# A change to a kernel

A Trainium2 kernel in raw Bass. Each change is traced through the code before it is run; then its result is given, and at the end why.

## The inputs

From the reference program:

~~~python
D_MODEL = 1024
BATCH = 1
SEQ = 1024
DEPTH = 1
ATTN_HEADS = 8
ATTN_HEAD_DIM = 64
ATTN_V_DIM = 2 * ATTN_HEAD_DIM
ROPE_THETA = 500000.0
ROPE_DIM = ATTN_HEAD_DIM // 4
Q_BLOCK = 128
GMLP_WIDTH = D_MODEL
GMLP_GROUPS = 8
GMLP_GROUP_DIM = GMLP_WIDTH // GMLP_GROUPS
GMLP_CHUNK = 128
PEER_HEADS = 8
PEER_KEYS = 128
PEER_EXPERTS = PEER_KEYS * PEER_KEYS
PEER_TOPK = 16
PEER_QDIM = 256
PEER_HALF = PEER_QDIM // 2
PEER_TOKEN_BLOCK = 128
NORM_EPS = 1e-6
N_MOD = 6
Q_COLS = ATTN_HEADS * 2 * ATTN_HEAD_DIM
K_COLS = ATTN_HEADS * 2 * ATTN_HEAD_DIM
V_COLS = ATTN_HEADS * ATTN_V_DIM
Z_COLS = 2 * GMLP_WIDTH
GATE_COLS = 2 * D_MODEL
IN_COLS = Q_COLS + K_COLS + V_COLS + Z_COLS + GATE_COLS
SPLITS = [Q_COLS, Q_COLS + K_COLS, Q_COLS + K_COLS + V_COLS, Q_COLS + K_COLS + V_COLS + Z_COLS]
kernel_name = "hybrid_diffattn_gmlp_peer_encoder"
~~~

The reference program's inputs, by name, type and shape:

~~~text
x: float32 [1, 1024, 1024]
c: float32 [1, 1024]
positions: int32 [1, 1024]
w_ada: float32 [1, 1024, 6144]
b_ada: float32 [1, 6144]
g_pre_mix: float32 [1, 1024]
g_post_mix: float32 [1, 1024]
w_in: float32 [1, 1024, 7168]
lambda_q1: float32 [1, 64]
lambda_k1: float32 [1, 64]
lambda_q2: float32 [1, 64]
lambda_k2: float32 [1, 64]
g_subln: float32 [1, 128]
w_attn_branch: float32 [1, 1024, 1024]
gmlp_ln_g: float32 [1, 1024]
gmlp_ln_b: float32 [1, 1024]
w_spatial: float32 [1, 8, 128, 128]
b_spatial: float32 [1, 8, 128]
w_gmlp_branch: float32 [1, 1024, 1024]
w_out: float32 [1, 1024, 1024]
g_pre_ffn: float32 [1, 1024]
g_post_ffn: float32 [1, 1024]
w_peer_q: float32 [1, 1024, 2048]
peer_sub_keys: float32 [1, 8, 2, 128, 128]
peer_u: float32 [1, 16384, 1024]
peer_v: float32 [1, 16384, 1024]
~~~

## The kernel

This version passes the check below. Parts that the changes do not touch are left out, as marked.

~~~python
import math
from contextlib import ExitStack
import numpy as np
import concourse.bass as bass
from concourse import mybir
F32 = mybir.dt.float32
F32R = mybir.dt.float32r
F16 = mybir.dt.float16
I32 = mybir.dt.int32
U32 = mybir.dt.uint32
ALU = mybir.AluOpType
ACT = mybir.ActivationFunctionType
AXX = mybir.AxisListType.X
P = 128
T = 1024
D = 1024
KT = D // P
TB = T // P
HALF = 512
HEADS = 8
MAP_DIM = 64
TOPK = 16
SIDES = 2 * HEADS
KEYS = 128
NMOD = 6 * KT
EPS = 1e-6
LAMBDA_INIT = 0.8 - 0.6 * math.exp(-0.3 * 0)
SCALE = MAP_DIM ** -0.5
ROPE_DIM = MAP_DIM // 4
ROPE_THETA = 500000.0
LOWEST = -3.0e38
# ... lines 32 to 38 stand in the diff
        self.nc, self.a = nc, a
        self.ctx = ExitStack()
        self.stage_sems = []
    def sb(self, ctx, name, shape, dt=F32):
        return ctx.enter_context(self.nc.sbuf_tensor(name, shape, dt))
    def sem(self, name):
        self.stage_sems.append(self.nc.alloc_semaphore(name=name))
        return self.stage_sems[-1]
    def stage_end(self):
        self.nc.all_engine_barrier()
        self.nc.clear_and_free_semaphores(self.stage_sems)
        self.nc.all_engine_barrier()
        self.stage_sems = []
    def scratch(self, name, shape):
        return self.nc.dram_tensor(name, shape, F32, kind="Internal").ap()
    def build(self):
        nc = self.nc
        with self.ctx:
            c = self.ctx
            self.ident = self.sb(c, "ident", [P, P])
# ... lines 59 to 63 left out
            self.coef = self.sb(c, "coef", [P, 4 * KT])
            self.lam = self.sb(c, "lam", [P, 1])
            self.psum = c.enter_context(nc.psum_tensor("psum", [P, 8, HALF], F32))
            self.gate_scr = self.scratch("gate_scratch", [2 * KT, P, T])
            self.u_scr = self.scratch("gelu_u_scratch", [KT, P, T])
# ... lines 69 to 78 stand in the diff
                hi = self.sb(acts, "in_hi", [P, KT, T], F32R)
                lo = self.sb(acts, "in_lo", [P, KT, T], F32R)
                with ExitStack() as rope_scope:
                    self.cos = self.sb(rope_scope, "cos", [P, T])
                    self.sin = self.sb(rope_scope, "sin", [P, T])
                    self.rotate = self.sb(rope_scope, "rotate", [P, P])
                    with ExitStack() as s:
                        x = self.sb(s, "x", [P, KT, T])
                        self.conditioning(x)
                        self.rms_modulate("pre_mix", x, self.coef[:, 0:KT], self.mod[:, 0:KT], hi, lo)
                        self.stage_end()
                    self.attention(hi, lo)
                    self.stage_end()
                self.gmlp_and_gates(hi, lo)
                self.stage_end()
                with ExitStack() as mixing:
                    wide = self.sb(mixing, "mixed", [P, KT, T])
                    self.branches(wide, hi, lo)
                    self.stage_end()
                    total = self.sb(mixing, "out_total", [P, T])
                    self.out_projection(wide, hi, lo, total)
                    self.stage_end()
                    x1 = self.sb(mixing, "x1", [P, KT, T])
                    self.add_normed("mix", wide, self.coef[:, KT:2 * KT], self.a["xT"].rearrange("(k p) t -> p k t", p=P), x1,
                                    self.x1_scr.rearrange("k p t -> p k t"), total=total, squares_too=True)
                    self.rms_modulate("pre_ffn", x1, self.coef[:, 2 * KT:3 * KT], self.mod[:, 3 * KT:4 * KT], hi, lo, summed_before=True)
                    self.stage_end()
                lists = [far.enter_context(nc.sbuf_tensor(name, [P, NG, P], dt, side="right"))
# ... lines 107 to 116 stand in the diff
        nc, a = self.nc, self.a
        NBUF = 4
        NOW = 2 * KT
        x_loaded = self.sem("x_loaded")
# ... lines 121 to 129 left out
        with ExitStack() as s:
            ada = self.sb(s, "ada", [P, NBUF, 2, D])
            cb = self.sb(s, "cb", [P, D])
            junk = self.sb(s, "junk", [P, 2, D])
# ... lines 134 to 141 left out
            with nc.Block() as block:
                @block.sync
                def _(sp):
                    sp.dma_start(cb[:], a["c"].to_broadcast([P, D])).then_inc(small, 16)
                    sp.dma_start(self.ident[:], a["ident"]).then_inc(small, 16)
# ... lines 147 to 169 left out
                def _(dve):
# ... lines 171 to 178 left out
                    for i in range(2):
                        dve.tensor_tensor_reduce(out=junk[:, i, 0:MAP_DIM], in0=lams[:, 2 * i], in1=lams[:, 2 * i + 1],
                                                 scale=1.0, scalar=0.0, op0=ALU.mult, op1=ALU.add,
# ... lines 182 to 217 left out
        for half in range(2):
            last = pe.matmul(to[half], self.ones_head[:], diag[:, half * HALF:(half + 1) * HALF], start=True, stop=True)
        return last
    def mean_square(self, name, src, rstd, sq, total=None, summed_before=False):
        nc, ps = self.nc, self.psum
# ... lines 223 to 229 left out
        spread = self.sem(f"{name}_spread")
# ... lines 231 to 278 left out
    def square_means(self, pe, bank, squares, ones, first=0):
# ... lines 280 to 285 left out
    def rms_modulate(self, name, x, gain, shift, hi, lo, summed_before=False):
# ... lines 287 to 291 left out
        with ExitStack() as s:
# ... lines 293 to 295 left out
            with nc.Block() as block:
                @block.vector
                def _(dve):
                    def scale(k):
# ... lines 300 to 315 left out
    def product3(self, pe, out, w_hi, w_lo, x_hi, x_lo, start, stop):
        pe.matmul(out, w_hi, x_hi, start=start, stop=False)
        pe.matmul(out, w_hi, x_lo, start=False, stop=False)
        return pe.matmul(out, w_lo, x_hi, start=False, stop=stop)
    def projection(self, name, wt, first, x_hi, x_lo, tiles, act_out=None, dve_out=None, pe_after=None, dve_after=None, pool_program=None,
# ... lines 321 to 330 left out
        with ExitStack() as c:
# ... lines 332 to 346 left out
            with nc.Block() as block:
# ... lines 348 to 367 left out
                def _(act):
                    def split(j, s):
                        act.wait_ge(loaded[s], j * 8 + (16 - 8 * s))
                        act.wait_ge(product, j + 1)
                        act.activation(flat(w_hi, s), raw[:, s], ACT.Copy).then_inc(w_hi_done, 1)
# ... lines 373 to 393 left out
                def _(dve):
                    dve.sem_inc(w_split, 2)
                    def split(j, s):
                        dve.wait_ge(w_hi_done, j + 1)
                        dve.tensor_tensor(flat(w_lo, s), raw[:, s], flat(w_hi, s).bitcast(F32), ALU.subtract).then_inc(w_split, 1)
# ... lines 399 to 473 left out
    def attention(self, h_hi, h_lo):
        nc, w = self.nc, self.a["w_in"]
        ps = self.psum
# ... lines 477 to 480 left out
        KK, QQ, VV = range(3)
# ... lines 482 to 497 left out
        mixed = self.sem("att_mixed")
        a_turned = self.sem("att_a_turned")
        a_hi_done = self.sem("att_a_hi")
        a_split = self.sem("att_a_split")
# ... lines 502 to 504 left out
        with ExitStack() as c:
# ... lines 506 to 546 left out
            SPLITS = {0: (QQ, 0), 2: (VV, 0), 4: (KK, 1)}
# ... lines 548 to 813 left out
        nc, a, ps = self.nc, self.a, self.psum
# ... lines 815 to 823 left out
        dotted = self.sem("gates_dotted")
# ... lines 825 to 916 left out
    def spatial(self, zv, rstd, w, bias, tables):
        nc, a, ps = self.nc, self.a, self.psum
# ... lines 919 to 926 left out
        v_hi_done = self.sem("spatial_v_hi")
        v_split = self.sem("spatial_v_split")
        mixed = self.sem("spatial_mixed")
        biased = self.sem("spatial_biased")
        gated = self.sem("spatial_gated")
        u_loaded = [self.sem(f"spatial_u_loaded{s}") for s in range(2)]
# ... lines 933 to 936 left out
        with ExitStack() as c:
# ... lines 938 to 944 left out
            with nc.Block() as block:
# ... lines 946 to 1014 left out
                def _(pe):
# ... lines 1016 to 1024 left out
                    def mix(j, s):
                        pe.wait_ge(v_split, j + 1)
                        pe.wait_ge(biased, j + 1)
                        for k in range(TB):
                            cols = slice(k * P, (k + 1) * P)
# ... lines 1030 to 1051 left out
    def head_norm(self, o, hi, lo):
        nc, ps = self.nc, self.psum
# ... lines 1054 to 1060 left out
        spread = self.sem("head_spread")
# ... lines 1062 to 1116 left out
    def load_gates(self, gate, first, g_loaded, also=lambda pool, it, s: None):
# ... lines 1118 to 1125 left out
    def attention_branch(self, wide, x_hi, x_lo, sg_hi, sg_lo):
        g_loaded = [self.sem(f"attn_gate_loaded{i}") for i in range(2)]
# ... lines 1128 to 1153 left out
    def spatial_branch(self, wide, x_hi, x_lo, m_hi, m_lo):
        g_loaded = [self.sem(f"spat_gate_loaded{i}") for i in range(2)]
# ... lines 1156 to 1193 left out
    def add_normed(self, name, y, coef, base_dram, x1, dst_dram, total=None, squares_too=False):
        nc, ps = self.nc, self.psum
# ... lines 1196 to 1201 left out
        with ExitStack() as c:
# ... lines 1203 to 1209 left out
            with nc.Block() as block:
# ... lines 1211 to 1217 left out
                def _(dve):
                    def scale(k):
# ... lines 1220 to 1255 left out
    def token_rows(self, h2_hi, h2_lo):
        nc, ps = self.nc, self.psum
# ... lines 1258 to 1260 left out
        with ExitStack() as c:
            rows = self.sb(c, "h2_rows", [P, 2, D])
            to = [ps[:, 2 * s:2 * s + 2].rearrange("p b t -> p (b t)") for s in range(2)]
            with nc.Block() as block:
                @block.tensor
                def _(pe):
                    for g in range(NG):
                        if g >= 2:
                            pe.wait_ge(copied, g - 1)
                        tok = slice((ND + g) * P, (ND + g + 1) * P)
# ... lines 1271 to 1276 left out
                def _(act):
                    for g in range(NG):
# ... lines 1279 to 1281 left out
                        act.activation(rows[:, g % 2], to[g % 2], ACT.Copy).then_inc(copied, 1)
                        act.wait_ge(copied, g + 1)
                        act.dma_start(self.h2_scr[g], rows[:, g % 2]).then_inc(stored[g % 2], 16)
                    for s in range(2):
                        act.wait_ge(stored[s], 16 * (NG // 2))
    def side_tops(self, h2_hi, h2_lo, vals, idxs):
        nc, a, ps = self.nc, self.a, self.psum
# ... lines 1289 to 1297 left out
        with ExitStack() as c:
# ... lines 1299 to 1301 left out
            with nc.Block() as block:
# ... lines 1303 to 1306 left out
                def _(act):
                    act.wait_ge(keys_loaded, 16)
                    act.activation(k_hi[:], k_raw[:], ACT.Copy).then_inc(keys_hi_done, 1)
                @block.vector
                def _(dve):
                    dve.wait_ge(keys_hi_done, 1)
                    dve.tensor_tensor(k_lo[:], k_raw[:], k_hi[:].bitcast(F32), ALU.subtract).then_inc(keys_split, 1)
# ... lines 1314 to 1319 left out
            def act_out(act, j, s, acc, emptied):
                act.wait_ge(scored, j + 1)
                act.activation(q_hi[:, s], acc, ACT.Copy).then_inc(q_hi_done, 1)
            def dve_out(dve, j, s, acc, emptied):
                dve.wait_ge(q_hi_done, j + 1)
                dve.tensor_tensor(q_lo[:, s], acc, q_hi[:, s].bitcast(F32), ALU.subtract).then_inc(emptied, 1)
            def top(dve, j, s):
# ... lines 1327 to 1351 left out
                assert n[0] == NTOPS
            def pe_after(pe, j, s, emptied):
# ... lines 1354 to 1357 left out
                for b in range(TB):
                    q = slice(b * P, (b + 1) * P)
# ... lines 1360 to 1368 left out
            self.projection("rq", a["w_peer"], 0, h2_hi, h2_lo, SIDES, act_out=act_out, dve_out=dve_out,
                            pe_after=pe_after, dve_after=top)
    def up_and_lists(self, vals, idxs, h2_hi, h2_lo, expert_at, expert_of, weight_of, dots):
        nc, a, ps = self.nc, self.a, self.psum
        SEL = HEADS * TOPK
        GROUP, QUAD = 8, 4
# ... lines 1375 to 1384 stand in the diff
        exp_out = self.sem("sc_exp_out")
        chosen = self.sem("sc_chosen")
        turned = self.sem("sc_turned")
        listed = self.sem("sc_listed")
# ... lines 1389 to 1395 left out
        u_loaded = [self.sem(f"sc_u_loaded{s}") for s in range(2)]
        u_hi_done = self.sem("sc_u_hi")
        u_split = self.sem("sc_u_split")
        hidden = self.sem("sc_hidden")
        gelu_done = self.sem("sc_gelu")
        h_stored = [self.sem(f"sc_h_stored{s}") for s in range(2)]
        hid = [ps[:, s] for s in range(2)]
        U_RING = 4
        TAIL = C - LATE
        PER_CHUNK = EARLY_DOTS // TAIL
        EXP_AT, CHOSEN_AT, TURN_AT, LIST_AT = 4, 9, 11, 14
        rows_loaded = [self.sem(f"sc_rows_loaded{s}") for s in range(2)]
        u_got = [self.sem(f"sc_u_got{r}") for r in range(U_RING)]
        dotted = self.sem("sc_dotted")
        SPLITS = 4
        u_hi = [h2_hi[:, 2 * r:2 * r + 2, HALF:T] for r in range(SPLITS)]
        u_lo = [h2_lo[:, 2 * r:2 * r + 2, HALF:T] for r in range(SPLITS)]
        with ExitStack() as c:
# ... lines 1414 to 1432 left out
            u_raw = self.sb(c, "sc_u_raw", [P, 2, D])
            gelu = self.sb(c, "sc_gelu_t", [P, 2, HALF])
            rows = [w[:].rearrange("k s g n -> k (s g n)").bitcast(F32) for w in (away, second)]
            flat_cand = (cand[:].rearrange("p h a b -> p (h a b)"), cand2[:].rearrange("p h c -> p (h c)"))
            u_rows = [flat_cand[r // 2][:, r % 2 * D:(r % 2 + 1) * D] for r in range(U_RING)]
            with nc.Block() as block:
                @block.sync
                def _(sp):
                    dst = self.route_scr.rearrange("i j (b t) -> b j i t", t=P)
                    def load(j):
                        if j >= C:
                            return
                        if j >= 2:
                            sp.wait_ge(u_split, j - 1)
                        sp.dma_start(u_raw[:, j % 2], a["peer_uT"][j]).then_inc(u_loaded[j % 2], 16)
# ... lines 1448 to 1453 left out
                    for b in range(ND + 1):
                        if b == ND:
                            sp.wait_ge(onehots, ND * GROUPS)
                            sp.dma_start(rows[0], self.h2_scr[0]).then_inc(rows_loaded[0], 16)
                        if b:
                            sp.wait_ge(staged, QUADS * b)
                        if b == ND:
                            sp.dma_start(rows[1], self.h2_scr[1]).then_inc(rows_loaded[1], 16)
# ... lines 1462 to 1469 left out
                    for s in range(2):
                        sp.wait_ge(h_stored[s], 16 * (C // 2))
                @block.gpsimd
                def _(pool):
                    pool.iota(iota16[:], [[1, TOPK]], base=0, channel_multiplier=0, allow_small_or_imprecise_dtypes=True).then_inc(iotas, 1)
                    pool.iota(key_of[:], [[1, KEYS]], base=0, channel_multiplier=0, allow_small_or_imprecise_dtypes=True).then_inc(iotas, 1)
                    every_u = self.u_rows.rearrange("i j d -> (i j) d")
                    def fetch_u(n):
                        r = n % U_RING
                        if n >= U_RING:
                            pool.wait_ge(dotted, n - U_RING + 1)
                        pool.indirect_dma_start(u_rows[r], None, every_u,
                                                bass.IndirectOffsetOnAxis(ap=expert_at[:, n // P, n % P:n % P + 1], axis=0)).then_inc(u_got[r], 16)
                    for j in range(C):
                        s, r = j % 2, j % SPLITS
                        pool.wait_ge(u_hi_done, j + 1)
                        pool.tensor_tensor(u_lo[r], u_raw[:, s].rearrange("p (h n) -> p h n", h=2), u_hi[r].bitcast(F32), ALU.subtract).then_inc(u_split, 1)
                        if j >= LATE + SPLITS - 1:
                            if j == LATE + SPLITS - 1:
                                pool.wait_ge(listed, NG)
# ... lines 1490 to 1494 left out
                def _(dve):
# ... lines 1496 to 1502 left out
                    def routing(n, part):
# ... lines 1504 to 1560 left out
                        elif part == 9:
# ... lines 1562 to 1566 left out
                            to = weight if g < 0 else weight_of[:, g].rearrange("p (h k) -> p h k", k=TOPK)
# ... lines 1568 to 1605 left out
                    def dot(n):
# ... lines 1607 to 1609 left out
                        dve.wait_ge(u_got[r], 16 * (n // U_RING + 1))
                        dve.tensor_tensor_reduce(out=u_rows[r], in0=u_rows[r], in1=rows[g], scale=1.0, scalar=0.0,
                                                 op0=ALU.mult, op1=ALU.add, accum_out=dots[:, g, n % P:n % P + 1]).then_inc(dotted, 1)
# ... lines 1613 to 1617 left out
                    dve.wait_ge(listed, NG)
                    for n in range(EARLY_DOTS):
                        dot(n)
                    dve.wait_ge(dotted, EARLY_DOTS)
                @block.scalar
                def _(act):
                    def split(j):
                        s = j % 2
                        act.wait_ge(u_loaded[s], 16 * (j // 2 + 1))
                        act.activation(u_hi[j % SPLITS], u_raw[:, s].rearrange("p (h n) -> p h n", h=2), ACT.Copy).then_inc(u_hi_done, 1)
                    def chunk(j):
                        s = j % 2
                        act.wait_ge(hidden, j + 1)
                        if j >= 2:
                            act.wait_ge(h_stored[s], 16 * (j // 2))
                        act.activation(gelu[:, s], hid[s], ACT.Gelu_apprx_tanh).then_inc(gelu_done, 1)
                        act.wait_ge(gelu_done, j + 1)
                        act.dma_start(self.h_scr[j], gelu[:, s]).then_inc(h_stored[s], 16)
# ... lines 1636 to 1651 left out
                    for b in range(ND):
# ... lines 1653 to 1664 left out
                        for q in range(GROUPS):
                            for quad in (2 * q, 2 * q + 1):
                                act.wait_ge(matrices, b * QUADS + quad + 1)
                                act.activation(stage[:, :, quad * QUAD:(quad + 1) * QUAD].rearrange("j i t -> j t i"),
                                               ps[:, 4 + quad % 4].rearrange("j (t i) -> j t i", i=KEYS), ACT.Copy).then_inc(staged, 1)
# ... lines 1670 to 1680 left out
                def _(pe):
                    def piece(j, k):
                        s, r = j % 2, j % SPLITS
                        if k == 0:
                            pe.wait_ge(u_split, j + 1)
                            if j >= 2:
                                pe.wait_ge(gelu_done, j - 1)
                        part, cols = k // 4, slice((k % 4) * P, (k % 4 + 1) * P)
                        last = self.product3(pe, hid[s], u_hi[r][:, part, cols], u_lo[r][:, part, cols], h2_hi[:, k, 0:HALF], h2_lo[:, k, 0:HALF],
                                             k == 0, k == KT - 1)
                        if k == KT - 1:
                            last.then_inc(hidden, 1)
                    for b in range(ND):
                        for i in range(AHEAD):
                            for k in range(KT):
                                piece(b * PER_BLOCK + i, k)
# ... lines 1697 to 1699 left out
                        for i in range(3):
                            last = pe.transpose(ps[:, 4, i * P:(i + 1) * P], picks[:, i], self.ident[:])
                        last.then_inc(turned, 1)
                        for q in range(GROUPS):
                            for unit in range(UNITS * q, UNITS * (q + 1)):
                                piece(b * PER_BLOCK + AHEAD + unit // KT, unit % KT)
                            pe.wait_ge(onehots, b * GROUPS + q + 1)
                            s = q % 2
                            for half in range(2):
# ... lines 1709 to 1713 left out
                                for t in range(QUAD):
                                    to = ps[:, 4 + quad % 4, t * KEYS:(t + 1) * KEYS]
                                    tok = half * QUAD + t
                                    pe.matmul(to, second[:, s, tok], w_hi[:, s, tok], start=True, stop=False)
                                    last = pe.matmul(to, second[:, s, tok], w_lo[:, s, tok], start=False, stop=True)
                                last.then_inc(matrices, 1)
                            if q == TURN_AT:
                                pe.wait_ge(chosen, 2 * b + 2)
                                if b >= 2:
                                    pe.wait_ge(listed, b - 1)
                                pe.transpose(ps[:, 2 + b % 2, 0:P], picks[:, 0], self.ident[:]).then_inc(turned, 1)
# ... lines 1725 to 1742 stand in the diff
        a_hi_done = self.sem("ex_a_hi")
        a_split = self.sem("ex_a_split")
        v_hi_done = self.sem("ex_v_hi")
        v_split = self.sem("ex_v_split")
        summed = self.sem("ex_summed")
        added = self.sem("ex_added")
        zeroed = self.sem("ex_zeroed")
        dotted = self.sem("ex_dotted")
# ... lines 1751 to 1796 stand in the diff
                    every_u = self.u_rows.rearrange("i j d -> (i j) d")
                    def fetch_u(n):
# ... lines 1799 to 1804 stand in the diff
                        r = m % V_RING
                        if m >= V_RING:
                            pool.wait_ge(mixed, m - V_RING + 1)
                        for lane in range(LANES):
# ... lines 1809 to 1866 stand in the diff
                            to = y[:, n, 0:HALF]
                            dve.wait_ge(summed, pair * KT + n + 1)
                            dve.tensor_tensor(to, to, ps[:, n % 4], ALU.add).then_inc(added, 1)
                    def gates(b):
                        dve.wait_ge(curved, b + 1)
                        dve.tensor_tensor(curve[:], curve[:], weight_of[:, b], ALU.mult).then_inc(gated, 1)
                    for j in range(C):
                        s, ring = j % 2, j % 4
                        if j % SEG == 0:
                            gates(j // SEG)
# ... lines 1877 to 1883 stand in the diff
                        if j == 2:
                            dve.wait_ge(zeroed, 2)
                        if j >= 2:
                            add(j // 2 - 1, tiles[0:1])
# ... lines 1888 to 1898 stand in the diff
                            add(j // 2 - 1, tiles[2:3])
                        for n in next_dots[2:3]:
                            dot(n)
                        if j >= 2:
                            add(j // 2 - 1, tiles[3:4])
                        for n in next_dots[3:4]:
                            dot(n)
                    add(C // 2 - 1, range(KT))
                @block.tensor
                def _(pe):
# ... lines 1909 to 1940 stand in the diff
                        for n in range(KT):
                            d = slice(n * P, (n + 1) * P)
                            if pair or n >= 4:
# ... lines 1944 to 1957 stand in the diff
def _columns(v):
    return np.asarray(v).reshape(-1, P).T
def kernel(**inputs):
    import concourse.bacc as bacc
# ... lines 1962 to 1965 left out
    half = ROPE_DIM // 2
# ... lines 1967 to 1973 left out
    arrays = {
# ... lines 1975 to 1977 left out
        "w_adaT": x["w_ada"][0].T.reshape(NMOD, P, D).transpose(1, 0, 2),
# ... lines 1979 to 1982 left out
        "ident": np.eye(P, dtype=np.float32),
# ... lines 1984 to 2003 left out
~~~

## The check

Each version is built for the chip and then run in the instruction-level simulator with its race detector on. The run must end, and the outputs must be finite and agree with the reference within bounds. A version can fail by a data race, a semaphore race, a deadlock, NaN or inf, wrong values, a read of memory that it has not written, or a refusal by the build. The simulator fills memory that was never written with NaN and refuses most reads of bytes that still belong to an earlier tile. The race detector takes semaphore waits and drains, with what follows from them, as order. Queue order serves between TensorE's matmuls and transposes, except in the row-tile case below; on another engine it does not order a compute instruction's write after an earlier compute instruction's read, whatever the distance. It also counts as data races, when nothing orders them, two engines on one PSUM bank and 32-partition quadrant, reads included; two matmuls from different row tiles of one tiling mode into one bank and quadrant; and two Pool instructions in which different Q7 cores both read or both write the same 16 partitions, the cores being counted from each operand's start partition. A wait on an engine's compute instruction covers its earlier compute instructions. Most reads of SBUF or PSUM bytes last written under another tensor's name are refused, padding included.

## Change 1, to the kernel above

~~~diff
--- before.py
+++ after.py
@@ -32,7 +32,8 @@
 WEIGHT_SCALE = 2.0 ** 14
 ND = 4
 NG = TB - ND
-EARLY_DOTS = 144
+EARLY_DOTS = 160
+EARLY_UPS = 64
 Q0, K0, V0, ZU0, ZV0, GA0, GG0 = 0, 8, 16, 24, 32, 40, 48
 class Layer:
     def __init__(self, nc, a):
@@ -69,10 +70,11 @@
             self.o_scr = self.scratch("attention_scratch", [HEADS, P, T])
             self.sg_scr = self.scratch("spatial_scratch", [KT, P, T])
             self.x1_scr = self.scratch("residual_scratch", [KT, P, T])
-            self.h_scr = self.scratch("hidden_scratch", [KEYS, P, HALF])
+            self.h_scr = self.scratch("hidden_scratch", [EARLY_UPS, P, HALF])
             self.route_scr = self.scratch("route_scratch", [KEYS, P, HALF])
             self.h2_scr = self.scratch("token_rows_scratch", [NG, P, D])
             self.u_rows = self.scratch("u_rows_scratch", [KEYS, P, D])
+            self.y_scr = self.scratch("y_scratch", [NG - 1, P, KT, P])
             self.b_ada = self.sb(c, "b_ada", [P, NMOD])
             far = c.enter_context(ExitStack())
             with ExitStack() as acts:
@@ -107,10 +109,9 @@
                          for name, dt in (("expert_at", U32), ("expert_of", U32), ("weight_of", F32))]
                 lists.append(far.enter_context(nc.sbuf_tensor("dots", [P, 2, P], F32, side="right")))
                 self.route(hi, lo, lists)
-            y = self.sb(c, "y", [P, KT, T])
-            self.experts(y, *lists)
-            self.stage_end()
-            far.close()
+                y = far.enter_context(nc.sbuf_tensor("y", [P, KT, T], F32, side="right"))
+                self.experts(hi, lo, y, *lists)
+                self.stage_end()
             self.finish(y)
             self.stage_end()
     def conditioning(self, x):
@@ -1375,10 +1376,10 @@
         PIECES = 8
         GROUPS = P // GROUP
         QUADS = P // QUAD
-        PER_BLOCK = 20
+        PER_BLOCK = 8
         AHEAD = 6
         UNITS = KT * (PER_BLOCK - AHEAD) // GROUPS
-        C = KEYS
+        C = EARLY_UPS
         LATE = ND * PER_BLOCK
         chain = self.sem("sc_chain")
         exp_in = self.sem("sc_exp_in")
@@ -1725,18 +1726,44 @@
                     for j in range(LATE, C):
                         for k in range(KT):
                             piece(j, k)
-    def experts(self, y, expert_at, expert_of, weight_of, dots):
+    def experts(self, h2_hi, h2_lo, y, expert_at, expert_of, weight_of, dots):
         nc, a, ps = self.nc, self.a, self.psum
         C = KEYS
         SEG = C // NG
+        SPAN = SEG // 2
         DOTS = P // SEG
         DOT_CHUNKS = (NG * P - EARLY_DOTS) // DOTS
+        DOT_PAIRS = DOT_CHUNKS // 2
+        FUSED = C - EARLY_UPS
         LANES = 4
         U_RING, V_RING = 4, 2
+        chunk_of, up_at, up_of = [], [], {}
+        for pair in range(C // 2):
+            twice = (pair + 1) * (FUSED - DOT_PAIRS) // DOT_PAIRS > pair * (FUSED - DOT_PAIRS) // DOT_PAIRS
+            for i in range(2):
+                j = 2 * pair + i
+                if pair < DOT_PAIRS and (i == 1 or twice):
+                    up_of[j] = len(up_at)
+                    chunk_of.append(EARLY_UPS + len(up_at))
+                    up_at.append(j)
+                else:
+                    chunk_of.append(j - len(up_at))
+        assert len(up_at) == FUSED and sorted(chunk_of) == list(range(C))
+        h_loads = [0, 0]
+        h_count = []
+        for j in range(C):
+            h_loads[j % 2] += j not in up_of
+            h_count.append(h_loads[j % 2])
         g_loaded = [self.sem(f"ex_g_loaded{i}") for i in range(2)]
         h_loaded = [self.sem(f"ex_h_loaded{i}") for i in range(2)]
         v_loaded = [self.sem(f"ex_v_loaded{i}") for i in range(2)]
-        rows_loaded = [self.sem(f"ex_rows_loaded{i}") for i in range(2)]
+        u_loaded = self.sem("ex_u_loaded")
+        u_hi_done = self.sem("ex_u_hi")
+        u_split = self.sem("ex_u_split")
+        hidden = self.sem("ex_hidden")
+        gelu_done = self.sem("ex_gelu")
+        rows_loaded = self.sem("ex_rows_loaded")
+        next_rows_loaded = self.sem("ex_next_rows_loaded")
         u_got = [self.sem(f"ex_u_got{i}") for i in range(U_RING)]
         v_got = [self.sem(f"ex_v_got{i}") for i in range(V_RING)]
         weighted = self.sem("ex_weighted")
@@ -1751,46 +1778,71 @@
         curved = self.sem("ex_curved")
         gated = self.sem("ex_gated")
         gates_turned = self.sem("ex_gates_turned")
+        gates_held = self.sem("ex_gates_held")
         spaced = self.sem("ex_spaced")
         mixed = self.sem("ex_mixed")
         row_copied = self.sem("ex_row_copied")
         row_turned = self.sem("ex_row_turned")
         row_placed = self.sem("ex_row_placed")
+        y_stored = self.sem("ex_y_stored")
+        y_back = self.sem("ex_y_back")
         with ExitStack() as c:
-            v_raw = self.sb(c, "v_raw", [P, 2, D])
             v_hi = self.sb(c, "v_hi", [P, 4, D], F32R)
             v_lo = self.sb(c, "v_lo", [P, 4, D], F32R)
             g = self.sb(c, "g", [P, 2, HALF])
             h = self.sb(c, "h", [P, 2, HALF])
-            act_hi = self.sb(c, "act_hi", [P, 4, HALF], F32R)
-            act_lo = self.sb(c, "act_lo", [P, 4, HALF], F32R)
-            rows = self.sb(c, "ex_rows", [P, 2, D])
             u_rows = self.sb(c, "ex_u_rows", [P, U_RING, D])
             v_rows = self.sb(c, "ex_v_rows", [P, V_RING * LANES, D])
             curve = self.sb(c, "ex_curve", [P, P])
-            spread = self.sb(c, "ex_spread", [P, (P + 1) * 32])
+            gates_t = self.sb(c, "ex_gates_t", [P, P])
+            spread = self.sb(c, "ex_spread", [P, (LANES * SPAN + 1) * 32])
             row = self.sb(c, "ex_row", [P, D])
-            gate_t = ps[:, 6, 0:P]
+            u_hi = [h2_hi[:, 2 * r:2 * r + 2, HALF:T] for r in range(2)]
+            u_lo = [h2_lo[:, 2 * r:2 * r + 2, HALF:T] for r in range(2)]
+            act_hi = [h2_hi[:, 4 + r, HALF:T] for r in range(4)]
+            act_lo = [h2_lo[:, 4 + r, HALF:T] for r in range(4)]
+            rows = y[:, 0:2, HALF:T]
+            u_raw = y[:, 2:4, HALF:T]
+            v_raw = [y[:, 4 + 2 * s:6 + 2 * s, HALF:T] for s in range(2)]
+            halves = lambda w: w.rearrange("p (h n) -> p h n", h=2)
+            gate_ps = ps[:, 6, 0:P]
+            turn_ps = ps[:, 6]
+            hid = ps[:, 7]
             row_ps = ps[:, 4:6].rearrange("p b t -> p (b t)")
-            turn_ps = ps[:, 6:8].rearrange("p b t -> p (b t)")
             on = 31
             with nc.Block() as block:
                 @block.sync
                 def _(sp):
-                    for g2 in range(1, 3):
-                        sp.dma_start(rows[:, g2 % 2], self.h2_scr[g2]).then_inc(rows_loaded[g2 % 2], 16)
+                    def load_u(i):
+                        if i >= FUSED:
+                            return
+                        if i:
+                            sp.wait_ge(u_split, i)
+                        sp.dma_start(u_raw, a["peer_uT"][EARLY_UPS + i].rearrange("p (h n) -> p h n", h=2)).then_inc(u_loaded, 16)
+                    load_u(0)
+                    sp.dma_start(rows, self.h2_scr[1].rearrange("p (h n) -> p h n", h=2)).then_inc(rows_loaded, 16)
                     for j in range(C):
                         s = j % 2
-                        if j == SEG:
-                            sp.wait_ge(dotted, 2 * P - EARLY_DOTS)
-                            sp.dma_start(rows[:, 1], self.h2_scr[3]).then_inc(rows_loaded[1], 16)
                         if j >= 2:
                             sp.wait_ge(a_split, j - 1)
-                        sp.dma_start(g[:, s], self.route_scr[j]).then_inc(g_loaded[s], 16)
-                        sp.dma_start(h[:, s], self.h_scr[j]).then_inc(h_loaded[s], 16)
+                        sp.dma_start(g[:, s], self.route_scr[chunk_of[j]]).then_inc(g_loaded[s], 16)
+                        if j not in up_of:
+                            sp.dma_start(h[:, s], self.h_scr[chunk_of[j]]).then_inc(h_loaded[s], 16)
                         if j >= 2:
                             sp.wait_ge(v_split, j - 1)
-                        sp.dma_start(v_raw[:, s], a["peer_v"][j]).then_inc(v_loaded[s], 16)
+                        sp.dma_start(v_raw[s], a["peer_v"][chunk_of[j]].rearrange("p (h n) -> p h n", h=2)).then_inc(v_loaded[s], 16)
+                        if j == 0:
+                            load_u(1)
+                            load_u(2)
+                        if j - 2 in up_of:
+                            load_u(up_of[j - 2] + 3)
+                    sp.wait_ge(v_split, C)
+                    sp.wait_ge(u_split, FUSED)
+                    sp.wait_ge(dotted, NG * P - EARLY_DOTS)
+                    sp.wait_ge(y_stored, 16 * (NG - 1))
+                    for b in range(NG - 1):
+                        sp.dma_start(y[:, :, HALF + b * P:HALF + (b + 1) * P], self.y_scr[b]).then_inc(y_back, 16)
+                    sp.wait_ge(y_back, 16 * (NG - 1))
                 @block.gpsimd
                 def _(pool):
                     every_v = a["peer_v"].rearrange("i j d -> (i j) d")
@@ -1799,6 +1851,8 @@
                         r, i = n % U_RING, n - EARLY_DOTS
                         if i >= U_RING:
                             pool.wait_ge(dotted, i - U_RING + 1)
+                        if n % P == U_RING - 1 and n // P > 1:
+                            pool.dma_start(rows, self.h2_scr[n // P].rearrange("p (h n) -> p h n", h=2)).then_inc(next_rows_loaded, 16)
                         pool.indirect_dma_start(u_rows[:, r], None, every_u,
                                                 bass.IndirectOffsetOnAxis(ap=expert_at[:, n // P, n % P:n % P + 1], axis=0)).then_inc(u_got[r], 16)
                     def fetch_v(m):
@@ -1809,58 +1863,107 @@
                             t = lane * 32 + m % 32
                             pool.indirect_dma_start(v_rows[:, r * LANES + lane], None, every_v,
                                                     bass.IndirectOffsetOnAxis(ap=expert_of[:, m // 32, t:t + 1], axis=0)).then_inc(v_got[r], 16)
+                    def split_low(i):
+                        if i >= FUSED:
+                            return
+                        pool.wait_ge(u_hi_done, i + 1)
+                        pool.tensor_tensor(u_lo[i % 2], u_raw, u_hi[i % 2].bitcast(F32), ALU.subtract).then_inc(u_split, 1)
+                    for i in range(2):
+                        split_low(i)
                     for j in range(C):
+                        if j in up_of:
+                            split_low(up_of[j] + 2)
                         if j < DOT_CHUNKS:
                             for i in range(DOTS):
                                 fetch_u(EARLY_DOTS + j * DOTS + i)
                         fetch_v(j)
                 @block.scalar
                 def _(act):
+                    def split(i):
+                        if i >= FUSED:
+                            return
+                        act.wait_ge(u_loaded, 16 * (i + 1))
+                        if i >= 2:
+                            act.wait_ge(hidden, i - 1)
+                        act.activation(u_hi[i % 2], u_raw, ACT.Copy).then_inc(u_hi_done, 1)
+                    def bend(j):
+                        i = up_of[j]
+                        act.wait_ge(hidden, i + 1)
+                        if j >= 2:
+                            act.wait_ge(weighted, j - 1)
+                        act.activation(h[:, j % 2], hid, ACT.Gelu_apprx_tanh).then_inc(gelu_done, 1)
+                        split(i + 2)
                     def parts(j):
                         s, ring = j % 2, j % 4
                         if j >= 4:
                             act.wait_ge(summed, KT * (j // 2 - 1))
                         act.wait_ge(weighted, j + 1)
-                        act.activation(act_hi[:, ring], g[:, s], ACT.Copy).then_inc(a_hi_done, 1)
+                        act.activation(act_hi[ring], g[:, s], ACT.Copy).then_inc(a_hi_done, 1)
                         act.wait_ge(v_loaded[s], 16 * (j // 2 + 1))
-                        act.activation(v_hi[:, ring], v_raw[:, s], ACT.Copy).then_inc(v_hi_done, 1)
+                        act.activation(halves(v_hi[:, ring]), v_raw[s], ACT.Copy).then_inc(v_hi_done, 1)
                     def row_out(b):
                         act.wait_ge(mixed, 32 * (b + 1))
+                        if b:
+                            act.wait_ge(y_stored, 16 * b)
                         act.activation(row[:], row_ps, ACT.Copy).then_inc(row_copied, 1)
-                    def place_row(b):
-                        act.wait_ge(row_turned, b + 1)
-                        tok = slice(HALF + b * P, HALF + (b + 1) * P)
-                        act.activation(y[:, :, tok], turn_ps.rearrange("p (k t) -> p k t", t=P), ACT.Copy).then_inc(row_placed, 1)
+                    def place_row(b, half):
+                        act.wait_ge(row_turned, 2 * b + half + 1)
+                        if b < NG - 1:
+                            act.activation(row[:, half * HALF:(half + 1) * HALF], turn_ps, ACT.Copy).then_inc(row_placed, 1)
+                            if half:
+                                act.wait_ge(row_placed, 2 * b + 2)
+                                act.dma_start(self.y_scr[b], row[:].rearrange("p (k t) -> p k t", t=P)).then_inc(y_stored, 16)
+                        else:
+                            act.activation(y[:, 4 * half:4 * half + 4, HALF + b * P:HALF + (b + 1) * P],
+                                           turn_ps.rearrange("p (k t) -> p k t", t=P), ACT.Copy).then_inc(row_placed, 1)
                     def gates_curve(b):
                         if b:
                             act.wait_ge(dotted, P * (b + 1) - EARLY_DOTS)
                         act.activation(curve[:], dots[:, b % 2], ACT.Gelu_apprx_tanh).then_inc(curved, 1)
+                    def space(b, part):
+                        if b or part:
+                            act.wait_ge(mixed, 32 * b + SPAN * part)
+                        to = spread[:, on:on + 32 * LANES * SPAN].rearrange("p (l m w) -> p l m w", l=LANES, w=32)[:, :, :, 0:1].rearrange("p l m w -> p l (m w)")
+                        act.activation(to, gates_t[:].rearrange("p (l m) -> p l m", l=LANES)[:, :, part * SPAN:(part + 1) * SPAN], ACT.Copy).then_inc(spaced, 1)
                     def gates_in(b):
                         if b:
                             row_out(b - 1)
                         act.wait_ge(gates_turned, b + 1)
+                        if b:
+                            act.wait_ge(spaced, 2 * b)
+                        act.activation(gates_t[:], gate_ps, ACT.Copy).then_inc(gates_held, 1)
                         act.wait_ge(zeroed, 1)
-                        act.activation(spread[:, on:on + 32 * P].rearrange("p (t w) -> p t w", w=32)[:, :, 0:1].rearrange("p t w -> p (t w)"),
-                                       gate_t, ACT.Copy).then_inc(spaced, 1)
+                        act.wait_ge(gates_held, b + 1)
+                        space(b, 0)
                         if b:
-                            place_row(b - 1)
+                            place_row(b - 1, 0)
+                            place_row(b - 1, 1)
+                    for i in range(2):
+                        split(i)
                     for j in range(C):
                         if j % SEG == 0:
                             gates_curve(j // SEG)
+                        if j in up_of:
+                            bend(j)
                         parts(j)
                         if j % SEG == 1:
                             gates_in(j // SEG)
+                        if j % SEG == SPAN + 1:
+                            space(j // SEG, 1)
                     row_out(NG - 1)
-                    place_row(NG - 1)
+                    place_row(NG - 1, 0)
+                    place_row(NG - 1, 1)
                 @block.vector
                 def _(dve):
                     dve.memset(spread[:], 0.0).then_inc(zeroed, 1)
                     def dot(n):
                         r, b, i = n % U_RING, n // P, n - EARLY_DOTS
-                        if i == 0 or n % P == 0:
-                            dve.wait_ge(rows_loaded[b % 2], 16 * (b // 3 + 1))
+                        if i == 0:
+                            dve.wait_ge(rows_loaded, 16)
+                        elif n % P == 0:
+                            dve.wait_ge(next_rows_loaded, 16 * (b - 1))
                         dve.wait_ge(u_got[r], 16 * (i // U_RING + 1))
-                        dve.tensor_tensor_reduce(out=u_rows[:, r], in0=u_rows[:, r], in1=rows[:, b % 2], scale=1.0, scalar=0.0,
+                        dve.tensor_tensor_reduce(out=halves(u_rows[:, r]), in0=halves(u_rows[:, r]), in1=rows, scale=1.0, scalar=0.0,
                                                  op0=ALU.mult, op1=ALU.add, accum_out=dots[:, b % 2, n % P:n % P + 1]).then_inc(dotted, 1)
                     def add(pair, tiles):
                         for n in tiles:
@@ -1877,7 +1980,10 @@
                         if j == 0:
                             dve.memset(y[:, :, 0:HALF], 0.0).then_inc(zeroed, 1)
                         dve.wait_ge(g_loaded[s], 16 * (j // 2 + 1))
-                        dve.wait_ge(h_loaded[s], 16 * (j // 2 + 1))
+                        if j in up_of:
+                            dve.wait_ge(gelu_done, up_of[j] + 1)
+                        else:
+                            dve.wait_ge(h_loaded[s], 16 * h_count[j])
                         dve.scalar_tensor_tensor(g[:, s], g[:, s], 1.0 / WEIGHT_SCALE, h[:, s], ALU.mult, ALU.mult).then_inc(weighted, 1)
                         tiles = range(4 * (j % 2), 4 * (j % 2) + 4)
                         next_dots = range(EARLY_DOTS + j * DOTS, EARLY_DOTS + (j + 1) * DOTS) if j < DOT_CHUNKS else range(0)
@@ -1888,11 +1994,11 @@
                         for n in next_dots[0:1]:
                             dot(n)
                         dve.wait_ge(a_hi_done, j + 1)
-                        dve.tensor_tensor(act_lo[:, ring], g[:, s], act_hi[:, ring].bitcast(F32), ALU.subtract).then_inc(a_split, 1)
+                        dve.tensor_tensor(act_lo[ring], g[:, s], act_hi[ring].bitcast(F32), ALU.subtract).then_inc(a_split, 1)
                         if j >= 2:
                             add(j // 2 - 1, tiles[1:2])
                         dve.wait_ge(v_hi_done, j + 1)
-                        dve.tensor_tensor(v_lo[:, ring], v_raw[:, s], v_hi[:, ring].bitcast(F32), ALU.subtract).then_inc(v_split, 1)
+                        dve.tensor_tensor(halves(v_lo[:, ring]), v_raw[s], halves(v_hi[:, ring]).bitcast(F32), ALU.subtract).then_inc(v_split, 1)
                         for n in next_dots[1:2]:
                             dot(n)
                         if j >= 2:
@@ -1909,32 +2015,49 @@
                     def turn_gates(b):
                         pe.wait_ge(gated, b + 1)
                         if b >= 2:
-                            pe.wait_ge(row_placed, b - 1)
-                        pe.transpose(gate_t, curve[:], self.ident[:]).then_inc(gates_turned, 1)
-                    def turn_row(b):
+                            pe.wait_ge(row_placed, 2 * (b - 1))
+                        pe.transpose(gate_ps, curve[:], self.ident[:]).then_inc(gates_turned, 1)
+                    def turn_row(b, half):
                         pe.wait_ge(row_copied, b + 1)
-                        pe.wait_ge(spaced, min(b + 2, NG))
+                        pe.wait_ge(gates_held, min(b + 2, NG))
+                        if half:
+                            pe.wait_ge(row_placed, 2 * b + 1)
+                        for k in range(4):
+                            at = (4 * half + k) * P
+                            last = pe.transpose(turn_ps[:, k * P:(k + 1) * P], row[:, at:at + P], self.ident[:])
+                        last.then_inc(row_turned, 1)
+                    def up(j):
+                        if j not in up_of:
+                            return
+                        i = up_of[j]
+                        pe.wait_ge(u_split, i + 1)
+                        if i:
+                            pe.wait_ge(gelu_done, i)
                         for k in range(KT):
-                            last = pe.transpose(turn_ps[:, k * P:(k + 1) * P], row[:, k * P:(k + 1) * P], self.ident[:])
-                        last.then_inc(row_turned, 1)
+                            part, cols = k // 4, slice((k % 4) * P, (k % 4 + 1) * P)
+                            last = self.product3(pe, hid, u_hi[i % 2][:, part, cols], u_lo[i % 2][:, part, cols], h2_hi[:, k, 0:HALF], h2_lo[:, k, 0:HALF],
+                                                 k == 0, k == KT - 1)
+                        last.then_inc(hidden, 1)
                     def mix(m, half):
                         r, at = m % V_RING, m % 32
                         if half == 0:
                             pe.wait_ge(v_got[r], 16 * LANES * (m // V_RING + 1))
-                            if at == 0:
-                                pe.wait_ge(spaced, m // 32 + 1)
-                                if m:
-                                    pe.wait_ge(row_copied, m // 32)
+                            if at % SPAN == 0:
+                                pe.wait_ge(spaced, m // SPAN + 1)
+                            if at == 0 and m:
+                                pe.wait_ge(row_copied, m // 32)
                         for lane in range(LANES):
-                            t = lane * 32 + at
-                            first = 32 * t + on - at
+                            first = 32 * (lane * SPAN + at % SPAN) + on - at
                             last = pe.matmul(ps[lane * 32:(lane + 1) * 32, 4 + half], spread[:, first:first + 32],
                                              v_rows[:, r * LANES + lane, half * HALF:(half + 1) * HALF], start=at == 0, stop=at == 31)
                         if half == 1:
                             last.then_inc(mixed, 1)
+                    turn_gates(0)
+                    for j in range(3):
+                        up(j)
                     for pair in range(C // 2):
                         m = 2 * pair
-                        if m % SEG == 0:
+                        if m and m % SEG == 0:
                             turn_gates(m // SEG)
                         pe.wait_ge(a_split, 2 * pair + 2)
                         pe.wait_ge(v_split, 2 * pair + 2)
@@ -1944,14 +2067,19 @@
                                 pe.wait_ge(added, pair * KT + n - 3)
                             for i in range(2):
                                 ring = (2 * pair + i) % 4
-                                last = self.product3(pe, ps[:, n % 4], v_hi[:, ring, d], v_lo[:, ring, d], act_hi[:, ring], act_lo[:, ring],
+                                last = self.product3(pe, ps[:, n % 4], v_hi[:, ring, d], v_lo[:, ring, d], act_hi[ring], act_lo[ring],
                                                      i == 0, i == 1)
                             last.then_inc(summed, 1)
-                            if n == 0 and m and m % SEG == 0:
-                                turn_row(m // SEG - 1)
+                            if n % 4 == 0 and m and m % SEG == 0:
+                                turn_row(m // SEG - 1, n // 4)
                             if n % 2:
                                 mix(m + n // 4, n // 2 % 2)
-                    turn_row(NG - 1)
+                            if n == 1:
+                                up(m + 3)
+                            if n == 6:
+                                up(m + 4)
+                    turn_row(NG - 1, 0)
+                    turn_row(NG - 1, 1)
 def _tiles(w):
     n = w.shape[1] // P
     return np.ascontiguousarray(w.reshape(KT, P, n, P).transpose(2, 1, 0, 3)).reshape(n, P, KT * P)
~~~

### Trace

1. The hunks in order.
   - Constants: EARLY_DOTS goes from 144 to 160; EARLY_UPS = 64 is new.
   - DRAM scratch: h_scr shrinks to 64 chunks; y_scr [3, P, 8, P] is new.
   - `y` moves to the right side of SBUF inside the `acts` scope, and `experts` gets hi and lo.
   - Route: PER_BLOCK goes from 20 to 8, C from 128 to 64.
   - Experts setup: chunk_of/up_at/up_of, h_count, new semaphores, scratch inside `y` and h2 halves, `hid` in bank 7, `turn_ps` narrowed to bank 6.
   - SP: load_u, remapped chunks, final y_scr reload.
   - Pool: next row load and split_low. ACT: split, bend, half-wise place_row, gates_t, space.
   - DVE: views and waits on gelu_done. PE: up(j), turn_row in halves, SPAN-sized mix.

2. Tables. C = 128, SEG = 32, SPAN = 16, DOT_CHUNKS = (512-160)/4 = 88, DOT_PAIRS = 44, FUSED = 64. `twice` is true when (pair+1)*20//44 > pair*20//44, which is pairs 2, 4, 6, 8, 10 modulo 11: 20 pairs. So 44+20 = 64 uses, and the assert holds. The first ups are j = 1, 3, 4, 5, 7, 8, 9. The other 64 slots take chunks 0..63, matching h_scr.

3. Route. UNITS = 8*2//16 = 1, so 16 units make two chunks per block; 6+2 = 8. LATE = 32, TAIL = 32, PER_CHUNK = 5. Dots 0..159 use rows[0] and rows[1], both loaded. The ACT chunk schedule and the end of the pool loop are left out, so nothing is concluded from them.

4. Space. Left and right long-lived: hi+lo 65536, y 32768, lists 6144, dots 1024, together 105472. Experts: v_hi+v_lo 32768, g+h 8192, u_rows 16384, v_rows 32768, curve+gates_t 1024, spread 65*32*4 = 8320, row 4096, together 103552. The sum is 209024 bytes. The roughly 208 KiB usable leaves about 3,800 for ident (512), coef (128), lam, b_ada (192) and the five omitted lines 59 to 63. The printed names mod (192) and ones_head (512 if [P, P]) leave room; the rest is not visible. No overflow follows from the printed lines.

5. Shared storage. u_hi uses h2_hi[:, 0:4, HALF:T], act_hi uses [:, 4:8, HALF:T], and up reads columns 0:HALF: disjoint. In y, rows, u_raw and v_raw take blocks 0:2, 2:4 and 4:8 of columns HALF:T. Could place_row(3) overwrite a live scratch? It waits for row_turned, whose PE source had already waited for v_split 128 and u_split 64; dots precede v_split 128 on DVE. SP's reload waits for dotted 352 and y_stored 48. This closes.

6. Rows reload: at n = 259, i = 99, pool has waited for dotted 96, which is dot 255 finished; dot 256 waits for next_rows_loaded 16. u_lo reuse: split(i) waits for hidden i-1 before u_hi_done, so chunk i-2 has been consumed. h reuse: bend waits for weighted j-1. These close.

7. Bank 6: turn_gates(b) waits for row_placed 2(b-1); turn_row(b-1, 0) waits for gates_held b+1; its second half waits for row_placed 2(b-1)+1. Bank 7: up waits for gelu_done i. No two engines meet there unordered.

8. First trips for progress. PE runs turn_gates(0), then up(1). Pair 0, n = 1: up(3) waits for gelu_done 1, bend(1) at ACT j = 1; nothing there needs later PE work. n = 6: up(4) waits for gelu_done 2, bend(3). ACT first runs gates_in(0), which has no place_row, then parts(2) and bend(3); `weighted` and `hidden` are available. An ordinary segment trip advances: at n = 1, up(m+3) needs at most bend(m+2), which needs parts(m+1), already reflected in a_split m+2.

9. Question: what happens at a segment edge, where gates_in(1) contains place_row? Take m = 32, pair 16. Pair 17 is 6 modulo 11: 18*20//44 = 8 and 17*20//44 = 7, so j = 34 is an up as well as j = 35. Ups before 34: 17 pairs plus 7 extras = 24. Hence up_of[33] = 23, up_of[34] = 24, up_of[35] = 25.

10. PE before the edge: pair 15 (m = 30) issues up(33) at n = 1 and up(34) at n = 6. up(34) waits for gelu_done 24, given by bend(33), which ACT runs at the start of j = 33. Then pair 16: turn_gates(1); a_split 34 and v_split 34 need parts(33), which precedes gates_in(1). n = 0: matmuls, then `turn_row(m // SEG - 1, n // 4)` = turn_row(0, 0). It waits for row_copied 1 (row_out(0)) and gates_held 2, both reachable, and raises row_turned to 1. n = 1: mix(32, 0) waits for spaced 3, from space(1, 0), also reachable. Then comes `if n == 1: up(m + 3)`, that is up(35).

11. up(35) runs `pe.wait_ge(gelu_done, i)` with i = 25. The value is 24 after bend(33); the 25th increment is bend(34) on ACT at j = 34.

12. ACT is still in gates_in(1) at j = 33. It runs row_out(0), gates_held, space(1, 0), place_row(0, 0) with row_turned 1, then place_row(0, 1): `act.wait_ge(row_turned, 2 * b + half + 1)` = 2. The second increment is turn_row(0, 1), issued by `if n % 4 == 0 and m and m % SEG == 0` at n = 4, after up(35) on the same PE stream.

13. So PE at n = 1 waits for bend(34), and ACT at j = 33 waits for PE at n = 4. Could another engine raise either count? gelu_done is incremented only in bend and row_turned only in turn_row. The cycle is closed and independent of timing. DVE soon waits too: weighting j = 34 needs gelu_done 25, and no later work on it frees either side.

14. Was there an earlier stop? The preceding pairs follow step 8. space(0, 1) at j = 17 waits for mixed 16, which pair 7 supplies. SP's load_u(up_of[j-2]+3) waits for a split_low tied to bend(j-2), after g[j] was issued. None blocks sooner.

15. Weighing: memory reuse, banks and space close as far as printed; the route's omitted schedule is a small remainder. The cross wait at pair 16, gelu_done 25 against row_turned 2, happens on every schedule. The forecast is a hang in the experts stage.

Verdict before the run: it deadlocks (chance of passing: 4 in 100).

### Result

The version deadlocked.

~~~text
DeadlockException: Deadlock detected!
simulate(): machine quiescent with 54 timeline(s) still parked — deadlock:
  core 0 I-16311: parked on SemWait { wait: SyncWait { sync_type: semaphore, id: 121, ant_name: Some("ex_a_split"), wait_mode: sem_ge_imm, wait_value: Some(35), wait_reg: None }, receive_overhead_ns: 0 }
  core 0 I-17850: parked on SemWait { wait: SyncWait { sync_type: semaphore, id: 107, ant_name: Some("ex_u_hi"), wait_mode: sem_ge_imm, wait_value: Some(27), wait_reg: None }, receive_overhead_ns: 35 }
  core 0 I-20349: parked on SemWait { wait: SyncWait { sync_type: semaphore, id: 135, ant_name: Some("ex_row_turned"), wait_mode: sem_ge_imm, wait_value: Some(2), wait_reg: None }, receive_overhead_ns: 8 }
  core 0 I-21884: parked on SemWait { wait: SyncWait { sync_type: semaphore, id: 110, ant_name: Some("ex_gelu"), wait_mode: sem_ge_imm, wait_value: Some(25), wait_reg: None }, receive_overhead_ns: 7 }
[cut]
~~~

## Trying a fix

Steps 11 to 13 found it: ex_gelu 25 is PE in up(35), ex_row_turned 2 is ACT in place_row(0, 1). The first half's turn needs nothing later, so issuing the second half before up(m + 3) suffices; every segment edge uses the same line.

~~~diff
--- before.py
+++ after.py
@@ -2071,6 +2071,6 @@
                                                      i == 0, i == 1)
                             last.then_inc(summed, 1)
-                            if n % 4 == 0 and m and m % SEG == 0:
-                                turn_row(m // SEG - 1, n // 4)
+                            if n < 2 and m and m % SEG == 0:
+                                turn_row(m // SEG - 1, n)
                             if n % 2:
                                 mix(m + n // 4, n // 2 % 2)
~~~

At pair 16 the second half now waits only for row_placed 1, which ACT gives after row_turned 1. ACT then leaves gates_in(1) and bend(34) raises gelu_done to 25. The second half also precedes the wait for added 129 at n = 4, which depends on DVE passing j = 34. Counts, banks and space stay the same. The edges at pairs 32 and 48 close too; code after the old stop has not run, so a hidden fault remains possible. Chance of passing: 87 in 100.

The patched version passed the check.

The run confirms that the patched version ends and agrees in the simulator; it was not run on a chip. The patch cures the fault and gives up the spacing between the halves: at n = 1 PE now waits for ACT's first copy. "ex_gelu 25 is PE in up(35)" says too much: DVE at j = 34 waits for the same count, and the printed line names no engine. "waits only for row_placed 1" omits `row_copied` 1 and `gates_held` 2, already met.

## Why change 1 failed

The rule is that two in-order engines stop for good when each waits for an increment that the other issues behind its own wait. It follows from the program order of the PE and ACT streams; the message shows both counts, and the patch, which moves only the second half's turn, removes the hang. Before the change one `turn_row` at n = 0 turned the whole row, and no `up` stood between it and `place_row`. A chip would hang too: the Trainium skill's hang page names unsatisfiable semaphore waits as a cause.

The trace in hindsight. Steps 9 to 13 decided it, and they hold. Recounted: 17 + 7 = 24 ups before j = 34, and 209024 bytes in step 4. The trace did not name a second wait at the same edge: `added` 129 at n = 4 needs DVE past its wait for gelu_done 25 at j = 34, so as long as ACT runs place_row(0, 1) before bend(34), the second half had to come before n = 4 as well as before `up(35)`. Step 4 left lines 59 to 63 open and supposed the shape of `ones_head`; step 3 left the route's schedule open. The passing run of the patched version settles both, the route's schedule for the simulator only.

To carry over. When interleaving new work on two in-order engines, list at each segment edge the waits of both streams in program order, and check that neither waits for an increment the other issues only behind its own wait. Include the edge where the schedule table doubles up, not only the first trips: here the edge at pair 16, just before the doubled pair 17.
